# A change to a kernel

A Trainium2 kernel in raw Bass. Each change is traced through the code before it is run; then its result is given, and at the end why.

## The inputs

From the reference program:

~~~python
D_MODEL = 1024
BATCH = 1
SEQ = 256
DEPTH = 2
N_EVEN = (DEPTH + 1) // 2
N_ODD = DEPTH // 2
HEAD_DIM = 64
CONV_W = 3
A_W = D_MODEL // 2
B_W = D_MODEL - A_W
POOL_WINDOWS = (2, 4, 8, 16)
N_POOL = len(POOL_WINDOWS)
POOL_G = B_W // N_POOL
EV_IN_W = 3 * A_W + B_W
MIX_W = A_W + B_W
H_FOX = D_MODEL // (2 * HEAD_DIM)
H_MOBA = D_MODEL // (2 * HEAD_DIM)
H_ATT = H_FOX + H_MOBA
ATT_W = H_ATT * HEAD_DIM
OD_IN_W = 3 * ATT_W + H_FOX
ATTN_SCALE = HEAD_DIM ** -0.5
FOX_Q_BLOCK = 128
MOBA_BLOCK = 256
MOBA_TOPK = 3
MOBA_Q_CHUNK = 32
T5_BUCKETS = 32
T5_MAX_DIST = 128
FORGET_BIAS_INIT = 2.0
D_FF = 2816
RMS_EPS = 1e-6
DEPTH_2 = 1
N_SB_HEADS = 8
N_DIFF_HEADS = 4
N_DIFF_MAPS = 2 * N_DIFF_HEADS
SB_WIDTH = N_SB_HEADS * HEAD_DIM
DIFF_V_DIM = 2 * HEAD_DIM
DIFF_WIDTH = N_DIFF_HEADS * DIFF_V_DIM
DIFF_QK_WIDTH = N_DIFF_MAPS * HEAD_DIM
MIX_WIDTH = SB_WIDTH + DIFF_WIDTH
IN_PROJ_WIDTH = 3 * SB_WIDTH + 2 * DIFF_QK_WIDTH + DIFF_WIDTH
CONV_WIDTH = 3
PLE_DIM = 256
def setup_inputs(seed=0):
    out = dict(first_inputs(seed))
    for name, value in second_inputs(seed + 1).items():
        if name != "x":
            out[name + "_2"] = value
    return out
def setup_inputs(seed=0):
    import zlib
    import numpy as np
    out = dict(_drawn_inputs(seed))
    spreads = {}
    factors = {'ffn_conv_b': 5.917,
     'lambda_q1_2': 6.802,
     'lambda_k1_2': 5.757,
     'lambda_q2_2': 171.904,
     'g_subln_2': 2.678,
     'conv_b_2': 4.535,
     'g_ple_2': 24.791,
     'lambda_k2_2': 64.0}
    for name, (base, spread) in spreads.items():
        noise = np.random.default_rng([zlib.crc32(name.encode()), seed]).standard_normal(out[name].shape)
        drawn = base * np.exp(spread * noise) if base else spread * noise
        out[name] = jnp.asarray(drawn.astype(out[name].dtype))
    for name, factor in factors.items():
        out[name] = (out[name] * factor).astype(out[name].dtype)
    return out
~~~

## The kernel

This version passes the check below. Parts that the changes do not touch are left out, as marked.

~~~python
import math
from contextlib import ExitStack
import concourse.bass as bass
import numpy as np
from concourse import mybir
P = 128
SEQ = 256
D = 1024
DC = D // P
FF = 2816
FC = FF // P
HALF = FC // 2
HD = 64
HEADS = 8
PAIRS = 8
PLE = 256 // P
RING = 4
SLOT = HALF * P
SPAN = 3 * P
# ... lines 20 to 22 left out
BUCKETS = 32
TABLE = 512
ROWS = 2 * HEADS + 2
POOLS = 4
# ... lines 27 to 29 left out
LAMBDA_INIT = 0.8 - 0.6 * math.exp(0.0)
PHASES = [("even_in", 4, DC), ("even_out", 2, DC), ("up0", 11, DC), ("down0", 4, HALF),
          ("qkv0", 6, DC), ("out0", 2, DC), ("up1", 11, DC), ("down1", 4, HALF),
# ... lines 33 to 39 stand in the diff
           ("taps0", TAPS * FC), ("bias0", FC), ("taps1", TAPS * FC), ("bias1", FC),
           ("taps2", TAPS * 2 * FC), ("bias2", 2 * FC), ("subln", 1), ("lambdas", 4), ("gate_bias", 1), ("mid", DC)]
MID = 4
# ... lines 43 to 46 left out
def build_program(nc, streams, x_in, p_in, vectors_in, pool_in, gate_in, rel_in, onehot_in, count_in, out):
    f32, f32r = mybir.dt.float32, mybir.dt.float32r
    ALU, ACT, AX = mybir.AluOpType, mybir.ActivationFunctionType, mybir.AxisListType
# ... lines 50 to 73 left out
        return name, i + (base[name] + 1)
    EARLY_UNITS = 3
    early_units = [(base[name] + 1, s) for name in ("out0", "out1") for s in range(EARLY_UNITS)]
# ... lines 77 to 82 stand in the diff
    table_dram = nc.dram_tensor("table_dram", (ROWS, TABLE), f32, kind="Internal").ap()
    toeplitz_dram = nc.dram_tensor("toeplitz_dram", (ROWS, P, SEQ), f32, kind="Internal").ap()
    with ExitStack() as ctx:
        def sb(name, shape, dt=f32):
            return ctx.enter_context(nc.sbuf_tensor(name, shape, dt))
        def sem(name):
            return ctx.enter_context(nc.semaphore(name))
        h = sb("h", [P, DC, SEQ])
        xs = sb("xs", [P, DC, 2, SEQ], f32r)
        ys = sb("ys", [P, FC, 2, SEQ], f32r)
        ps = sb("ps", [P, PLE, 2, SEQ], f32r)
# ... lines 94 to 99 left out
        rstd = sb("rstd", [P, SEQ])
        acc = sb("acc", [P, SEQ])
# ... lines 102 to 106 left out
        ident = sb("ident", [P, P])
        ones = sb("ones", [P, P])
        neg_tri = sb("neg_tri", [P, P])
        neg_ones = sb("neg_ones", [P, P])
        ident_r = sb("ident_r", [P, P], f32r)
        not_past_r = sb("not_past_r", [P, P], f32r)
        sel = sb("sel", [P, HEADS, P], f32r)
        fcum = sb("fcum", [P, SEQ])
        neg_fcum = sb("neg_fcum", [P, 2, SEQ], f32r)
        row_max = sb("row_max", [P, 2, 4])
        row_sum = sb("row_sum", [P, 2, 4])
# ... lines 118 to 124 stand in the diff
        counts = early[:, 0:POOLS * PAD].rearrange("p (g t) -> p g t", g=POOLS)
        pool_w = early[:, 1024:1024 + POOLS * P].rearrange("p (g d) -> p g d", g=POOLS)
        p_raw = early[:, 1536:1536 + PLE * SEQ].rearrange("p (c t) -> p c t", c=PLE)
        onehot = early[0:BUCKETS + 1, 2048:2048 + TABLE]
        rel = early[0:BUCKETS + 1, 2560:2560 + ROWS]
        table = early[0:ROWS, 3072:3072 + TABLE]
        not_past = early[:, 3584:3584 + P]
        sel_raw = early[:, 4096:4096 + HEADS * P].rearrange("p (a b) -> p a b", a=HEADS)
        def slot(n, a, b):
            return work[:, n, a:b]
        def two(n, width):
            return work[:, n, 0:2 * width].rearrange("p (c t) -> p c t", c=2)
# ... lines 137 to 139 left out
        root = slot(4, 512, 768)
        mid_sum = slot(3, 512, 768)
# ... lines 142 to 149 stand in the diff
        ple_z, ple_s, ple_t = halves(0), halves(1), halves(2)
        scores_sb = [halves(0), halves(1)]
# ... lines 152 to 156 left out
        first_squares = work[:, 0:3, :].rearrange("p a b -> p (a b)")[:, 0:DC * SEQ].rearrange("p (c t) -> p c t", c=DC)
        psum = ctx.enter_context(nc.psum_tensor("psum", [P, 8, 512], f32))
        proj, aux = psum[:, 0:RING, :], psum[:, RING:2 * RING, :]
# ... lines 160 to 164 left out
        gate_bank, forget_bank = psum[0:HEADS, 7, SEQ:2 * SEQ], psum[:, 7, SEQ:SEQ + 2 * HEADS]
        EARLY = QKV_BANKS
# ... lines 167 to 172 stand in the diff
            bank = (2 if n % 2 == 0 else RING) + parity
            return psum[:, bank:bank + 1, 0:SEQ]
        mid_square = aux[:, 0:2, 0:SEQ]
# ... lines 176 to 179 left out
        pool_landed = sem("pool_landed")
# ... lines 181 to 183 left out
        units_done = sem("units_done")
        bank_read = sem("bank_read")
# ... lines 186 to 188 left out
        square_used = sem("square_used")
        stat_ready = sem("stat_ready")
        root_ready = sem("root_ready")
        mid_mean = sem("mid_mean")
        mid_root = sem("mid_root")
        yh_ready = sem("yh_ready")
        ys_ready = sem("ys_ready")
# ... lines 196 to 200 left out
        pool_step = sem("pool_step")
        dve_step = sem("dve_step")
# ... lines 203 to 208 stand in the diff
        gated = sem("gated")
        value_ready = sem("value_ready")
        inner_ready = sem("inner_ready")
        table_sum = sem("table_sum")
        table_ready = sem("table_ready")
        table_out = sem("table_out")
        toeplitz_out = sem("toeplitz_out")
# ... lines 216 to 221 stand in the diff
        fgate_log = sem("fgate_log")
        f_sums = sem("f_sums")
        f_turned = sem("f_turned")
# ... lines 225 to 259 left out
        def column(name, m):
            if isinstance(m, int):
                return vec[:, COLUMN[name] + m:COLUMN[name] + m + 1]
            return vec[:, ds(m + COLUMN[name], 1)]
        def each_quad(engine, first, end, body, steps=None, per_quad=0):
# ... lines 265 to 290 left out
        def _(sp):
# ... lines 292 to 304 left out
            for tile, source in ((counts, count_in), (pool_w, pool_in)):
                sp.dma_start(tile, source).then_inc(pool_landed, 16)
            for name, quads, _ in PHASES:
# ... lines 308 to 312 left out
                if name == "even_in":
                    load_quad(1)
                    for tile, source in ((p_raw, p_in), (onehot, onehot_in), (rel, rel_in), (gate_w[:, :, :], gate_in)):
                        sp.dma_start(tile, source).then_inc(consts_landed, 16)
# ... lines 317 to 327 left out
        def _(pool):
            steps = Steps(pool, pool_step)
            def split_phase(name, first, end):
                tiles = tiles_of[name]
                def split_quad(i):
                    q = i + base[name]
                    for s in pool_slots(name, q):
                        pool.wait_ge(hi_ready, q * RING + s + 1)
                        high, low = split_weights(q, s, tiles * P)
                        nc.gpsimd.tensor_tensor(low, raw[:, s, 0:tiles * P], high.bitcast(f32), ALU.subtract)\
                          .then_inc(lo_ready[s], 1)
                if name in ("out0", "out1"):
                    for i in range(first, end):
                        split_quad(i)
                else:
                    each_quad(pool, first, end, split_quad)
# ... lines 344 to 349 stand in the diff
            nc.gpsimd.memset(neg_tri[:, :], -1.0)
            nc.gpsimd.memset(ident[:, :], 0.0)
            steps(nc.gpsimd.memset(sel_raw, 0.0))
            split_phase("even_in", 1, 2)
# ... lines 354 to 363 stand in the diff
                    split_phase(name, 0, 1)
                if others:
                    split_phase(name, 1, quads)
            pool.wait_ge(gained, POOL_OUT)
            pool.wait_ge(last_scale, 1)
            for m in range(POOL_OUT):
                nc.gpsimd.tensor_tensor(h[:, m, :], h[:, m, :], rstd[:, :], ALU.mult).then_inc(pool_out_ready, 1)
        @block.scalar
        def _(act):
            steps = Steps(act, act_step)
            def round_unit(q, s, tiles):
                act.wait_ge(raw_landed[s], (q + 1) * 16)
                if not isinstance(q, int) or q >= 1 and (q, s) not in early_units:
                    act.wait_ge(units_done, q * RING + s - 3)
                nc.scalar.activation(split_weights(q, s, tiles * P)[0], raw[:, s, 0:tiles * P], ACT.Copy).then_inc(hi_ready, 1)
            def round_ahead(name, i, s):
                target, q = ahead(name, i, s)
                if target:
                    round_unit(q, s, tiles_of[target])
# ... lines 383 to 386 left out
            def wait_square(n, m):
                act.wait_ge(square_used, m + (DC * n - 1))
            def square_chunk(n, m, parity):
                nc.scalar.activation(squares(n, parity), h[:, ds(m, 1), :], ACT.Square).then_inc(square_ready, 1)
            def norm_chunk(n, m, parity):
                wait_square(n, m)
                nc.scalar.activation(xs[:, ds(m, 1), 0, :], h[:, ds(m, 1), :], ACT.Identity,
                                     scale=column(VECTORS[n][0], m)).then_inc(xh_ready, 1)
# ... lines 395 to 397 left out
            def norm_root(n):
                nc.scalar.preload_act_table(ACT.Sqrt)
                act.wait_ge(stat_ready, n + 1)
                if n == MID:
                    act.wait_ge(mid_mean, 1)
                    nc.scalar.activation(root, mid_sum, ACT.Sqrt).then_inc(root_ready, 1)
                    nc.scalar.activation(mid_rms, stat, ACT.Sqrt, bias=eps[:, :], scale=1.0 / D).then_inc(mid_root, 1)
                else:
                    nc.scalar.activation(root, stat, ACT.Sqrt, bias=eps[:, :], scale=1.0 / D).then_inc(root_ready, 1)
            nc.scalar.preload_act_table(ACT.Identity)
            act.wait_ge(vectors_landed, 16)
            for n in range(4):
# ... lines 410 to 412 left out
                for m in (2 * n, 2 * n + 1):
                    nc.scalar.activation(xs[:, m, 0, :], h[:, m, :], ACT.Identity, scale=column("mix0", m)).then_inc(xh_ready, 1)
                if n == 0:
                    round_unit(0, 0, DC)
# ... lines 417 to 439 stand in the diff
            act.dma_start(table_dram, table).then_inc(table_out, 16)
            def residual_out(name, n):
                def body(i):
                    for s in range(RING):
                        final = final_unit(name, i, s)
                        if not final and not is_early(name, i, s):
                            round_ahead(name, i, s)
                        act.wait_ge(bank_read, (i + base[name]) * RING + s + 1)
                        norm_chunk(n, i * RING + s, s % 2)
                        if final:
                            round_ahead(name, i, s)
                phase(name, body)
            def residual_down(name, n):
                def body(i):
                    for s in range(RING):
# ... lines 455 to 457 left out
                        if s >= 2:
                            act.wait_ge(bank_read, (i + base[name]) * RING + 2 * (s - 1))
# ... lines 460 to 463 left out
            def up(name, layer, func, chunks, both):
                taps, bias_name = f"taps{layer}", f"bias{layer}"
                def last_tap(target, padded, chunk):
                    nc.scalar.activation(target, padded[:, 2:2 + SEQ], ACT.Identity, bias=column(bias_name, chunk),
                                         scale=column(taps, chunk + 2 * chunks)).then_inc(conv_begun, 1)
                def round_product(p, c):
                    act.wait_ge(inner_ready, p + (layer * FC + 1))
                    nc.scalar.activation(ys[:, ds(p, 1), 0, :], up_a[:, c:c + 1, :], ACT.Copy).then_inc(yh_ready, 1)
                def body(i):
                    q = i + base[name]
                    begins = isinstance(i, int) and i == 0
                    for c in range(2):
# ... lines 476 to 479 left out
                        act.wait_ge(bank_read, q * RING + 2 * c + 1)
# ... lines 481 to 486 left out
                        if both:
                            act.wait_ge(bank_read, q * RING + 2 * c + 2)
# ... lines 489 to 494 left out
            def attention(layer, name, out_name):
# ... lines 496 to 513 left out
                def copy_turned(n):
# ... lines 515 to 524 left out
                    source = stick_values if order[n][0] == "stick" else turned_banks[:, :, SPAN:SPAN + P]
                    nc.scalar.activation(qkv[:, 3 * n + 2, :].rearrange("p (b d) -> p b d", b=2), source, ACT.Copy)\
                      .then_inc(turned_read, 1)
                def round_out(n):
# ... lines 529 to 533 left out
                    if n >= 2:
                        act.wait_ge(ys_ready, ys_base["att1"] + n - 1)
                    nc.scalar.activation(diff_o[n % 2], out_bank, ACT.Copy)
                    nc.scalar.activation(diff_sq, out_bank, ACT.Square).then_inc(diff_copied, 1)
                def diff_root(n):
                    act.wait_ge(diff_mean, n + 1)
                    steps(nc.scalar.activation(diff_r, diff_x, ACT.Ln))
                    nc.scalar.activation(diff_r, diff_r, ACT.Exp, scale=-0.5).then_inc(diff_guess, 1)
# ... lines 542 to 591 left out
            nc.scalar.activation(sel[:, :, :], sel_raw, ACT.Copy).then_inc(masks_rounded, 1)
# ... lines 593 to 615 left out
            for i in range(quads_of["ple"]):
                for s in range(RING):
# ... lines 618 to 626 left out
                    nc.scalar.activation(h[:, m, :], h[:, m, :], ACT.Identity, scale=column("final", m)).then_inc(gained, 1)
        @block.vector
        def _(dve):
            steps = Steps(dve, dve_step)
            def split_unit(q, s, tiles):
                dve.wait_ge(hi_ready, q * RING + s + 1)
                high, low = split_weights(q, s, tiles * P)
                nc.vector.tensor_tensor(low, raw[:, s, 0:tiles * P], high.bitcast(f32), ALU.subtract).then_inc(lo_ready[s], 1)
            def split_ahead(name, i, s):
                target, q = ahead(name, i, s)
                if target and s not in pool_slots(target, q):
                    split_unit(q, s, tiles_of[target])
# ... lines 639 to 642 left out
            def norm_low(n, m):
                dve.wait_ge(xh_ready, m + (DC * n + 1))
                nc.vector.scalar_tensor_tensor(xs[:, ds(m, 1), 1, :], h[:, ds(m, 1), :], column(VECTORS[n][0], m),
                                               xs[:, ds(m, 1), 0, :].bitcast(f32), ALU.mult, ALU.subtract).then_inc(xl_ready, 1)
            def add_square(n, m, parity):
                dve.wait_ge(square_ready, m + (DC * n + 1))
                dve.wait_ge(square_used, m + DC * n)
                if n == MID:
                    nc.vector.tensor_tensor(mid_acc[:, :], mid_acc[:, :], mid_square[:, parity, :], ALU.add)
                nc.vector.tensor_tensor(acc[:, :], acc[:, :], squares(n, parity)[:, 0, :], ALU.add).then_inc(square_used, 1)
            def norm_scale(n):
                if n == MID:
                    dve.wait_ge(stat_ready, n + 1)
                    steps(nc.vector.tensor_scalar(mid_sum, stat, EPS / D, EPS * EPS, ALU.mult, ALU.add))
                    nc.vector.scalar_tensor_tensor(mid_sum, mid_stat, 1.0 / D, mid_sum, ALU.mult, ALU.add).then_inc(mid_mean, 1)
                dve.wait_ge(root_ready, n + 1)
                steps(nc.vector.reciprocal(rstd[:, :], root))
            def scaled(out_ap, s, q):
                dve.wait_ge(units_done, q * RING + s + 1)
                return nc.vector.tensor_tensor(out_ap, proj[:, s, 0:SEQ], rstd[:, :], ALU.mult)
            def low_ys(chunk, source, name, count):
                dve.wait_ge(yh_ready, count + (ys_base[name] + 1))
                nc.vector.tensor_tensor(ys[:, chunk, 1, :], source, ys[:, chunk, 0, :].bitcast(f32), ALU.subtract)\
                  .then_inc(ys_ready, 1)
            def tap(out_ap, padded, taps, chunk, chunks, k):
                return nc.vector.scalar_tensor_tensor(out_ap, padded[:, k:k + SEQ], column(taps, chunk + k * chunks), out_ap,
                                                      ALU.mult, ALU.add)
            nc.vector.memset(ones[:, :], 1.0).then_inc(ones_ready, 1)
            nc.vector.memset(eps[:, :], EPS)
            nc.vector.memset(mid_acc[:, :], 0.0)
            steps(nc.vector.memset(lam[:, :], 0.0))
# ... lines 674 to 677 left out
            nc.vector.tensor_tensor(lam[:, 0:2], vec[:, L:L + 2], vec[:, L + 2:L + 4], ALU.mult).then_inc(lam_prod, 1)
            for m in range(DC):
# ... lines 680 to 690 stand in the diff
            steps(last)
            norm_scale(0)
            def small_work():
                A, M = COLUMN["attn2"], COLUMN["mid"]
                nc.vector.tensor_tensor(vec[:, A:A + DC], vec[:, A:A + DC], vec[:, M:M + DC], ALU.mult)
                dve.wait_ge(ph_ready, 1)
# ... lines 697 to 741 stand in the diff
                    small_work()
            def clear_acc():
                steps(nc.vector.memset(acc[:, :], 0.0))
            def residual_out(name, n):
                clear_acc()
                def body(i):
                    q = i + base[name]
                    for s in range(RING):
                        m = i * RING + s
                        dve.wait_ge(units_done, q * RING + s + 1)
                        nc.vector.tensor_tensor(h[:, ds(m, 1), :], h[:, ds(m, 1), :], unit_bank(name, i, s), ALU.add)\
                          .then_inc(bank_read, 1)
# ... lines 754 to 756 left out
                        dve.wait_ge(bank_read, q * RING + s + 1)
# ... lines 758 to 762 left out
            def residual_down(name, n):
                clear_acc()
                def body(i):
# ... lines 766 to 768 left out
                    for c in range(2):
                        m = i * 2 + c
                        dve.wait_ge(units_done, q * RING + 3 + c)
                        nc.vector.tensor_tensor(h[:, ds(m, 1), :], h[:, ds(m, 1), :], proj[:, c:c + 1, 0:SEQ], ALU.add)\
                          .then_inc(bank_read, 2)
# ... lines 774 to 776 left out
                        dve.wait_ge(bank_read, q * RING + 2 * c + 2)
# ... lines 778 to 782 left out
            def up(name, layer, chunks, both):
# ... lines 784 to 786 left out
                def product(p, c, value_unit):
# ... lines 788 to 790 left out
                    else:
                        dve.wait_ge(bank_read, value_unit)
                    nc.vector.tensor_tensor(up_a[:, c, :], up_s[:, c, :], up_v[:, c, :], ALU.mult).then_inc(inner_ready, 1)
                def low_product(p, c):
                    dve.wait_ge(yh_ready, p + (ys_base[name] + 1))
                    nc.vector.tensor_tensor(ys[:, ds(p, 1), 1, :], up_a[:, c:c + 1, :], ys[:, ds(p, 1), 0, :].bitcast(f32),
                                            ALU.subtract).then_inc(ys_ready, 1)
                def body(i):
                    q = i + base[name]
                    begins = isinstance(i, int) and i == 0
                    for c in range(2):
                        p = i * 2 + c
                        begun = (p + layer * FC) * (2 if both else 1) - (layer * FC if both else 0)
                        scaled(up_u[:, c, 2:2 + SEQ], 2 * c, q).then_inc(bank_read, 1)
# ... lines 805 to 811 left out
                        tap(up_a[:, c, :], up_u[:, c, :], taps, p, chunks, 0).then_inc(conv_ready, 1)
                        split_ahead(name, i, 2 * c)
                        scaled(up_g[:, c, 2:2 + SEQ] if both else up_v[:, c, :], 2 * c + 1, q).then_inc(bank_read, 1)
                        split_ahead(name, i, 2 * c + 1)
                        if both:
                            dve.wait_ge(conv_begun, begun + 2)
                            steps(tap(up_v[:, c, :], up_g[:, c, :], taps, p + FC, chunks, 1))
                            tap(up_v[:, c, :], up_g[:, c, :], taps, p + FC, chunks, 0).then_inc(value_ready, 1)
# ... lines 820 to 825 left out
            def attention(layer, name, out_name):
                order = pairs[layer]
                def read_out(u):
                    dve.wait_ge(units_done, base[name] * RING + u + 1)
                    nc.vector.tensor_tensor(qkv[:, u, :], qkv_bank(u), rstd[:, :], ALU.mult).then_inc(bank_read, 1)
                def split_next(u):
                    split_ahead(name, u // RING, u % RING)
                def logits(n):
# ... lines 834 to 846 left out
                    first = steps.mark(nc.vector.scalar_tensor_tensor(e[:, :, 0:P], S[:, :, 0:P], HD ** -0.5, b[:, :, P:SEQ],
# ... lines 848 to 1018 left out
        def _(pe):
# ... lines 1020 to 1081 left out
            def attention(layer, name, out_name, n_norm):
                order = pairs[layer]
                q0 = base[name]
                def qkv_unit(u):
                    read = q0 * RING + (0 if u == EARLY else u - QKV_BANKS + 1)
                    unit(q0 + u // RING, u % RING, qkv_bank(u), from_xs, ALL, read=read).then_inc(units_done, 1)
                def values(n, b, a, z):
                    return qkv[:, 3 * n + 2, b * P + a:b * P + z]
                def scores(n):
                    N = PAIRS * layer + n
                    kind, c = order[n]
                    pe.wait_ge(bank_read, q0 * RING + 3 * n + 2)
# ... lines 1094 to 1127 left out
                def turn(n):
                    N = PAIRS * layer + n
                    pe.wait_ge(bank_read, q0 * RING + max(3 * n + 3, EARLY + 1))
                    if n >= 1:
                        pe.wait_ge(turned_read, N)
                    for b in range(2):
                        target = stick_values[:, b, :] if order[n][0] == "stick" else turned_banks[:, b, SPAN:SPAN + P]
# ... lines 1135 to 1151 left out
                def weigh(n):
                    N = PAIRS * layer + n
                    kind = order[n][0]
                    if n == 0:
                        pe.wait_ge(root_ready, n_norm + 1)
# ... lines 1157 to 1162 left out
                    else:
                        pe.wait_ge(ys_ready, ys_base[f"att{layer}"] + n)
# ... lines 1165 to 1174 left out
                def diff_squares(n):
                    pe.wait_ge(diff_copied, n + 1)
                    nc.tensor.matmul(diff_stat, ones[:, :], diff_sq, start=True, stop=True).then_inc(diff_sum, 1)
# ... lines 1178 to 1181 left out
                if layer == 0:
                    pe.wait_ge(root_ready, n_norm + 1)
# ... lines 1184 to 1208 left out
                def out_unit(s, tiles, **flags):
                    ready = (lambda t: pe.wait_ge(ys_ready, ys_base[f"att{layer}"] + t + 1)) if s == 0 else None
# ... lines 1211 to 1234 left out
                    out_unit(3, most, stop=False)
                for s in range(RING):
                    out_unit(s, range(DC - 1, DC), start=False).then_inc(units_done, 1)
# ... lines 1238 to 1246 stand in the diff
                    for w, part in ((0, 0), (0, 1), (1, 0)):
                        last = nc.tensor.matmul(gate_bank, gate_s[:, w, t, :], xs[:, t, part, :],
                                                start=t == 0 and w + part == 0, stop=t == DC - 1 and w == 1)
                last.then_inc(fgate_sum, 1)
# ... lines 1251 to 1263 stand in the diff
                    if j == 0 and s < 2:
                        continue
# ... lines 1266 to 1281 stand in the diff
            pe.wait_ge(masks_rounded, 1)
            attention(0, "qkv0", "out0", 2)
            from_norm("up1", 3)
            down_phase("down1", "up1")
            attention(1, "qkv1", "out1", 4)
# ... lines 1287 to 1289 left out
            for i in range(quads_of["ple"]):
                q = i + base["ple"]
                for s in range(RING):
                    if i == 0 and s == 3:
                        pe.wait_ge(root_ready, 7)
                    pe.wait_ge(lo_ready[s], q + 1)
                    pe.wait_ge(bank_read, slot_read(q, s))
# ... lines 1297 to 1302 left out
                    unit(q, s, slot_bank(s), from_xs, ALL, ready=ready, read=slot_read(q, s)).then_inc(units_done, 1)
                    if i == 0 and s == 0:
                        statistics(6)
            pe.wait_ge(square_used, DC * 8 - 1)
            pe.wait_ge(bank_read, total * RING)
            nc.tensor.matmul(stat, ones[:, :], acc[:, :], start=True, stop=False)
            pe.wait_ge(square_ready, DC * 8)
            nc.tensor.matmul(stat, ones[:, :], squares(7, (DC - 1) % 2)[:, 0, :], start=False, stop=True).then_inc(stat_ready, 1)
def weight_units(w, order, split=1):
    tiles = w.reshape(-1, P, w.shape[1] // P, P).transpose(2, 1, 0, 3)[order]
    m, _, k, _ = tiles.shape
    return np.ascontiguousarray(tiles.reshape(m, P, split, k // split, P).transpose(0, 2, 1, 3, 4)).reshape(m * split, P, -1)
def channel_columns(v):
    return np.ascontiguousarray(v.reshape(-1, P).T)
def distance_bucket():
# ... lines 1318 to 1323 left out
    rows[bucket, np.arange(TABLE)] = 1.0
    rows[BUCKETS, dist < 0] = NEG
    return rows
def kernel(**inputs):
    import concourse.bacc as bacc
    from concourse.bass_utils import run_bass_kernel_spmd as run
    a = {k: np.asarray(v) for k, v in inputs.items()}
    arrays = {}
    even_order = [c + j for j in range(4) for c in (12, 4, 8, 0)]
    up_order = [c for p in range(FC) for c in (p, FC + p)]
# ... lines 1334 to 1341 stand in the diff
        arrays[f"down{layer}"] = np.ascontiguousarray(
            weight_units(w_down, natural, split=2).reshape(DC // 2, 2, 2, P, HALF * P).transpose(0, 2, 1, 3, 4)).reshape(2 * DC, P, -1)
    late_pairs = [*range(4, 8), *range(4)]
    arrays["qkv0"] = weight_units(a["od_w_in"][0][:, :3 * D], [part * DC + c for c in late_pairs for part in range(3)])
    arrays["out0"] = weight_units(a["od_w_out"][0][late_first], natural)
    arrays["qkv1"] = weight_units(a["w_in_2"][0], [kind + 4 * part + c for kind in (12, 0) for c in range(4) for part in range(3)])
    arrays["out1"] = weight_units(a["w_o_2"][0][late_first], natural)
    arrays["ple"] = np.concatenate([weight_units(a["w_ple_gate_2"][0], natural), weight_units(a["w_ple_proj_2"][0], natural)], axis=2)
    lambdas = np.zeros((P, 4), np.float32)
# ... lines 1351 to 1367 left out
    rel = np.zeros((BUCKETS + 1, ROWS), np.float32)
    rel[:BUCKETS, :HEADS], rel[:BUCKETS, HEADS:2 * HEADS] = a["rel_bias"], a["rel_bias_2"]
    rel[BUCKETS] = 1.0
    arrays["rel"] = rel
    arrays["onehot"] = distance_bucket()
    window = np.array([2 << g for g in range(POOLS)])[:, None]
# ... lines 1374 to 1384 left out
~~~

## The check

Each version is built for the chip and then run in the instruction-level simulator with its race detector on. The run must end, and the outputs must be finite and agree with the reference within bounds. A version can fail by a data race, a semaphore race, a deadlock, NaN or inf, wrong values, a read of memory that it has not written, or a refusal by the build. The simulator fills memory that was never written with NaN and refuses most reads of bytes that still belong to an earlier tile.

## Change 1, to the kernel above

~~~diff
--- before.py
+++ after.py
@@ -33,7 +33,7 @@
           ("qkv1", 6, DC), ("out1", 2, DC), ("up2", 11, DC), ("down2", 4, HALF),
           ("ple", 2, DC + PLE)]
 POOL_SLOTS = {name: ((), ()) for name, _, _ in PHASES}
-POOL_SLOTS |= {"even_in": ((2,), (0, 2)), "even_out": ((0, 2), ()), "out0": ((0, 2), ()), "out1": ((0, 2), ())}
+POOL_SLOTS |= {"even_in": ((2,), ()), "out0": ((0, 2), ()), "out1": ((0, 2), ())}
 POOL_SLOTS |= {name: ((), (0, 2)) for name in ("up0", "up1", "up2")}
 VECTORS = [("mix0", DC), ("ffn0", DC), ("mix1", DC), ("ffn1", DC), ("attn2", DC), ("ffn2", DC),
            ("ple", DC), ("final", DC), ("even_taps", TAPS * 4), ("pool_scale", POOLS),
@@ -77,6 +77,8 @@
     def is_early(name, i, s):
         return isinstance(i, int) and (base[name] + i + 1, s) in early_units
     def pool_slots(name, q):
+        if (name, q) == ("even_in", 1):
+            return (2,)
         return POOL_SLOTS[name][0 if isinstance(q, int) and q == base[name] else 1]
     def final_unit(name, i, s):
         return isinstance(i, int) and i == quads_of[name] - 1 and s == RING - 1
@@ -118,7 +120,7 @@
         row_inv = sb("row_inv", [P, 2, 4])
         row_forget = sb("row_forget", [P, 2, HEADS])
         diff = sb("diff", [P, 4, SEQ])
-        lam = sb("lam", [P, 8])
+        lam = sb("lam", [P, 10])
         eps = sb("eps", [P, 1])
         PAD = 16
         early = qkv[:, :, :].rearrange("p c t -> p (c t)")
@@ -142,8 +144,8 @@
         mid_rms = bias[:, HEADS, :]
         pool_u, pool_a, pool_b = slot(0, 0, PAD + SEQ), slot(0, 272, 272 + PAD + SEQ), slot(1, 0, PAD + SEQ)
         even_cv = slot(1, 272, 272 + TAPS - 1 + SEQ)
-        even_c, even_a, even_b = slot(2, 0, SEQ), slot(2, 256, 512), slot(2, 512, 768)
-        even_y, even_p = slot(3, 0, SEQ), slot(3, 256, 512)
+        even_c, even_b = slot(2, 0, SEQ), slot(2, 512, 768)
+        pool_raw, rstd_squared = slot(3, 256, 512), slot(4, 0, SEQ)
         up_u, up_g = two(0, TAPS - 1 + SEQ), two(1, TAPS - 1 + SEQ)
         up_s = two(3, SEQ)
         gate_z, gate_l = work[0:HEADS, 3, 0:SEQ], work[0:HEADS, 3, 256:512]
@@ -167,6 +169,7 @@
         def qkv_bank(u):
             return turned_banks[:, 0, 0:SEQ] if u == EARLY else psum[:, u % QKV_BANKS, 0:SEQ]
         up_a, up_v = aux[:, 0:2, 0:SEQ], aux[:, 2:4, 0:SEQ]
+        even_z, even_y, pool_y = aux[:, 0, 0:SEQ], aux[:, 1, 0:SEQ], aux[:, 2, 0:SEQ]
         def squares(n, parity):
             if n == 7:
                 return last_square[:, parity:parity + 1, :]
@@ -203,6 +206,9 @@
         act_step = sem("act_step")
         pooled_in = sem("pooled_in")
         pooled = sem("pooled")
+        z_scaled = sem("z_scaled")
+        window_sums = sem("window_sums")
+        windowed = sem("windowed")
         even_ready = sem("even_ready")
         conv_begun = sem("conv_begun")
         conv_ready = sem("conv_ready")
@@ -216,6 +222,7 @@
         bias_landed = sem("bias_landed")
         lam_prod = sem("lam_prod")
         lam_sum = sem("lam_sum")
+        lam_kept = sem("lam_kept")
         lam_exp = sem("lam_exp")
         fgate_sum = sem("fgate_sum")
         fgate_in = sem("fgate_in")
@@ -344,6 +351,16 @@
             def pick(out_ap, compare, fill, at, pattern, per_row):
                 return nc.gpsimd.affine_select(out=out_ap, in_=out_ap, compare_op=compare, fill=fill, base=at, pattern=pattern,
                                                channel_multiplier=per_row)
+            def window_sum(j):
+                pool.wait_ge(z_scaled, j + 1)
+                width, source = 1, pool_u
+                for target in (pool_a, pool_b, pool_a, pool_b)[:j + 1]:
+                    steps(nc.gpsimd.tensor_tensor(target[:, PAD:PAD + SEQ], source[:, PAD:PAD + SEQ],
+                                                  source[:, PAD - width:PAD - width + SEQ], ALU.add))
+                    width, source = 2 * width, target
+                if j == 0:
+                    pool.wait_ge(pool_landed, 2 * 16)
+                nc.gpsimd.tensor_tensor(source[:, PAD:2 * PAD], source[:, PAD:2 * PAD], counts[:, j, :], ALU.mult).then_inc(window_sums, 1)
             split_phase("even_in", 0, 1)
             nc.gpsimd.memset(neg_ones[:, :], -1.0)
             nc.gpsimd.memset(not_past, 0.0)
@@ -354,10 +371,12 @@
             pick(ident[:, :], ALU.not_equal, 1.0, 0, [[-1, P]], 1)
             pick(neg_tri[:, :], ALU.is_ge, 0.0, 0, [[-1, P]], 1)
             pick(not_past, ALU.is_gt, NEG, 0, [[1, P]], -1)
-            split_phase("even_in", 2, 3)
+            window_sum(0)
             steps(pick(sel_raw, ALU.not_equal, HD ** 0.5, 0, [[-1, HEADS], [0, P]], 1))
-            split_phase("even_in", 3, 4)
+            window_sum(1)
             pick(sel_raw, ALU.not_equal, HD ** 0.5, -HD, [[-1, HEADS], [0, P]], 1).then_inc(masks_ready, 1)
+            window_sum(2)
+            window_sum(3)
             for name, quads, _ in PHASES[1:]:
                 first, others = POOL_SLOTS[name]
                 if first:
@@ -417,23 +436,30 @@
             round_unit(0, 2, DC)
             nc.scalar.activation(first_squares, h[:, :, :], ACT.Square).then_inc(square_ready, DC)
             round_unit(0, 3, DC)
+            def copy_pooled(j):
+                act.wait_ge(units_done, RING * j + 1)
+                nc.scalar.activation(pool_raw, proj[:, 0, 0:SEQ], ACT.Copy).then_inc(pooled_in, 1)
+            copy_pooled(0)
             round_ahead("even_in", 0, 0)
             norm_root(0)
             def side_input():
                 act.wait_ge(consts_landed, 4 * 16)
                 nc.scalar.activation(gate_s[:, 0, :, :], gate_w[:, :, :], ACT.Copy)
                 nc.scalar.activation(ps[:, :, 0, :], p_raw, ACT.Copy).then_inc(ph_ready, 1)
-                act.wait_ge(lam_sum, 1)
-                nc.scalar.activation(lam[:, 2:4], aux[:, 1, 0:2], ACT.Exp).then_inc(lam_exp, 1)
+                act.wait_ge(lam_kept, 1)
+                nc.scalar.activation(lam[:, 2:4], lam[:, 8:10], ACT.Exp).then_inc(lam_exp, 1)
             def round_ys(chunk, source, scale=1.0, func=ACT.Copy):
                 nc.scalar.activation(ys[:, chunk, 0, :], source, func, scale=scale).then_inc(yh_ready, 1)
             for j in range(quads_of["even_in"]):
-                for s in range(1 if j == 0 else 0, RING):
+                if j:
+                    copy_pooled(j)
+                    round_ahead("even_in", j, 0)
+                for s in range(1, RING):
                     round_ahead("even_in", j, s)
-                act.wait_ge(pooled, j + 1)
-                round_ys(2 * j, aux[:, 0, 0:SEQ], scale=column("pool_scale", j), func=ACT.Identity)
                 act.wait_ge(even_ready, j + 1)
-                round_ys(2 * j + 1, even_y)
+                round_ys(2 * j, even_y)
+                act.wait_ge(windowed, j + 1)
+                round_ys(2 * j + 1, pool_y, scale=column("pool_scale", j), func=ACT.Identity)
                 if j == 2:
                     side_input()
             act.wait_ge(table_ready, 1)
@@ -680,11 +706,17 @@
                 norm_low(0, m)
                 if m == 1:
                     split_unit(0, 0, DC)
+                    dve.wait_ge(lam_sum, 1)
+                    nc.vector.tensor_copy(lam[:, 8:10], aux[:, 1, 0:2]).then_inc(lam_kept, 1)
                 if m == 5:
                     split_unit(0, 1, DC)
             dve.wait_ge(square_ready, DC)
-            nc.vector.tensor_reduce(acc[:, :], first_squares.rearrange("p c t -> p t c"), AX.X, ALU.add).then_inc(square_used, DC)
+            for half in (4, 2):
+                steps(nc.vector.tensor_tensor(first_squares[:, 0:half, :], first_squares[:, 0:half, :],
+                                              first_squares[:, half:2 * half, :], ALU.add))
+            nc.vector.tensor_tensor(acc[:, :], first_squares[:, 0, :], first_squares[:, 1, :], ALU.add).then_inc(square_used, DC)
             split_unit(0, 3, DC)
+            split_ahead("even_in", 0, 0)
             dve.wait_ge(square_used, DC)
             for padded, width in ((pool_u, PAD), (pool_a, PAD), (pool_b, PAD), (even_cv, TAPS - 1)):
                 last = nc.vector.memset(padded[:, 0:width], 0.0)
@@ -697,45 +729,42 @@
                 nc.vector.tensor_tensor(gate_s[:, 1, :, :], gate_w[:, :, :], gate_s[:, 0, :, :].bitcast(f32), ALU.subtract)
                 nc.vector.tensor_tensor(ps[:, :, 1, :], p_raw, ps[:, :, 0, :].bitcast(f32), ALU.subtract).then_inc(ps_ready, 1)
                 dve.wait_ge(table_sum, 1)
-                nc.vector.tensor_copy(table, aux[0:ROWS, 2, :]).then_inc(table_ready, 1)
+                nc.vector.tensor_copy(table, aux[0:ROWS, 3, :]).then_inc(table_ready, 1)
                 dve.wait_ge(lam_exp, 1)
                 steps(nc.vector.tensor_tensor(lam[:, 4:5], lam[:, 3:4], lam[:, 2:3], ALU.subtract))
                 nc.vector.tensor_scalar(lam[:, 5:6], lam[:, 4:5], -LAMBDA_INIT, None, ALU.add)
                 nc.vector.tensor_scalar(lam[:, 6:7], column("subln", 0), SUBLN_KEEP, None, ALU.mult)
+            steps(nc.vector.tensor_tensor(rstd_squared, rstd[:, :], rstd[:, :], ALU.mult))
             for j in range(quads_of["even_in"]):
-                scaled(pool_u[:, PAD:PAD + SEQ], 0, j).then_inc(bank_read, 1)
-                dve.wait_ge(bank_read, RING * j + 1)
-                window, source = 1, pool_u
-                for target in (pool_a, pool_b, pool_a, pool_b)[:j + 1]:
-                    steps(nc.vector.tensor_tensor(target[:, PAD:PAD + SEQ], source[:, PAD:PAD + SEQ],
-                                                  source[:, PAD - window:PAD - window + SEQ], ALU.add))
-                    window, source = 2 * window, target
-                if j == 0:
-                    dve.wait_ge(pool_landed, 2 * 16)
-                steps(nc.vector.tensor_tensor(source[:, PAD:2 * PAD], source[:, PAD:2 * PAD], counts[:, j, :], ALU.mult))
-                if j >= 1:
-                    dve.wait_ge(pooled, j)
-                nc.vector.scalar_tensor_tensor(even_p, source[:, PAD:PAD + SEQ], 1.0 / window, pool_u[:, PAD:PAD + SEQ],
-                                               ALU.mult, ALU.subtract).then_inc(pooled_in, 1)
-                split_ahead("even_in", j, 0)
-                scaled(even_c, 1, j).then_inc(bank_read, 1)
+                dve.wait_ge(units_done, RING * j + 2)
+                dve.wait_ge(pooled_in, j + 1)
+                nc.vector.tensor_tensor(even_c, proj[:, 1, 0:SEQ], rstd_squared, ALU.mult).then_inc(bank_read, 2)
+                if j:
+                    split_ahead("even_in", j, 0)
                 split_ahead("even_in", j, 1)
-                scaled(even_a, 2, j).then_inc(bank_read, 1)
+                dve.wait_ge(pooled, j + 1)
+                nc.vector.tensor_tensor(pool_u[:, PAD:PAD + SEQ], even_z, rstd[:, :], ALU.mult).then_inc(z_scaled, 1)
+                dve.wait_ge(units_done, RING * j + 3)
+                dve.wait_ge(bank_read, RING * j + 2)
+                nc.vector.tensor_tensor(even_cv[:, 2:2 + SEQ], proj[:, 2, 0:SEQ], even_c, ALU.mult).then_inc(bank_read, 1)
+                dve.wait_ge(bank_read, RING * j + 3)
+                steps(nc.vector.tensor_scalar(even_y, even_cv[:, 2:2 + SEQ], column("even_taps", j + 2 * 4), None, ALU.mult))
+                steps(tap(even_y, even_cv, "even_taps", j, 4, 1))
+                steps(tap(even_y, even_cv, "even_taps", j, 4, 0))
                 split_ahead("even_in", j, 2)
-                dve.wait_ge(bank_read, RING * j + 3)
-                steps(nc.vector.tensor_tensor(even_cv[:, 2:2 + SEQ], even_c, even_a, ALU.mult))
-                steps(nc.vector.tensor_scalar(even_a, even_cv[:, 2:2 + SEQ], column("even_taps", j + 2 * 4), None, ALU.mult))
-                steps(tap(even_a, even_cv, "even_taps", j, 4, 1))
-                steps(tap(even_a, even_cv, "even_taps", j, 4, 0))
                 scaled(even_b, 3, j).then_inc(bank_read, 1)
                 dve.wait_ge(bank_read, RING * j + 4)
-                nc.vector.tensor_tensor(even_y, even_a, even_b, ALU.mult).then_inc(even_ready, 1)
+                nc.vector.tensor_tensor(even_y, even_y, even_b, ALU.mult).then_inc(even_ready, 1)
+                dve.wait_ge(window_sums, j + 1)
+                sums = pool_b if j % 2 else pool_a
+                nc.vector.scalar_tensor_tensor(pool_y, sums[:, PAD:PAD + SEQ], 1.0 / (2 << j), pool_u[:, PAD:PAD + SEQ],
+                                               ALU.mult, ALU.subtract).then_inc(windowed, 1)
                 if j < quads_of["even_in"] - 1:
                     split_ahead("even_in", j, 3)
-                dve.wait_ge(yh_ready, 2 * j + 1)
-                nc.vector.scalar_tensor_tensor(ys[:, 2 * j, 1, :], aux[:, 0, 0:SEQ], column("pool_scale", j),
-                                               ys[:, 2 * j, 0, :].bitcast(f32), ALU.mult, ALU.subtract).then_inc(ys_ready, 1)
-                low_ys(2 * j + 1, even_y, "even_in", 2 * j + 1)
+                low_ys(2 * j, even_y, "even_in", 2 * j)
+                dve.wait_ge(yh_ready, 2 * j + 2)
+                nc.vector.scalar_tensor_tensor(ys[:, 2 * j + 1, 1, :], pool_y, column("pool_scale", j),
+                                               ys[:, 2 * j + 1, 0, :].bitcast(f32), ALU.mult, ALU.subtract).then_inc(ys_ready, 1)
                 if j == quads_of["even_in"] - 1:
                     split_ahead("even_in", j, 3)
                 if j == 2:
@@ -1238,9 +1267,8 @@
                 out_rest(out_name)
             def tables():
                 pe.wait_ge(consts_landed, 4 * 16)
-                nc.tensor.matmul(aux[0:ROWS, 2, :], rel, onehot, start=True, stop=True).then_inc(table_sum, 1)
-                pe.wait_ge(lam_prod, 1)
-                nc.tensor.matmul(aux[:, 1, 0:2], ones[:, :], lam[:, 0:2], start=True, stop=True).then_inc(lam_sum, 1)
+                pe.wait_ge(root_ready, 1)
+                nc.tensor.matmul(aux[0:ROWS, 3, :], rel, onehot, start=True, stop=True).then_inc(table_sum, 1)
             def forget_gates():
                 pe.wait_ge(ps_ready, 1)
                 for t in range(DC):
@@ -1251,13 +1279,15 @@
             pe.wait_ge(ones_ready, 1)
             for _ in range(WARM_UP):
                 nc.tensor.matmul(aux[:, 1, 0:P], ones[:, :], ones[:, :], start=True, stop=True)
+            pe.wait_ge(lam_prod, 1)
+            nc.tensor.matmul(aux[:, 1, 0:2], ones[:, :], lam[:, 0:2], start=True, stop=True).then_inc(lam_sum, 1)
             def pool_product(j):
                 pe.wait_ge(pooled_in, j + 1)
                 if j == 0:
                     pe.wait_ge(pool_landed, 2 * 16)
                 else:
-                    pe.wait_ge(ys_ready, 2 * j - 1)
-                nc.tensor.matmul(aux[:, 0, 0:SEQ], pool_w[:, j, :], even_p, start=True, stop=True).then_inc(pooled, 1)
+                    pe.wait_ge(z_scaled, j)
+                nc.tensor.matmul(even_z, pool_w[:, j, :], pool_raw, start=True, stop=True).then_inc(pooled, 1)
             begin(0, (0, 1), slot_bank, lambda s: None, from_xs, lambda t: pe.wait_ge(xl_ready, t + 1), late=2)
             for j in range(quads_of["even_in"]):
                 for s in range(RING):
@@ -1266,16 +1296,15 @@
                     unit(j, s, slot_bank(s), from_xs, ALL, read=slot_read(j, s)).then_inc(units_done, 1)
                     if j == 0 and s == 2:
                         statistics(0)
-                    if j == 1 and s == 0:
-                        pool_product(0)
-                if j >= 1:
-                    pool_product(j)
-                if j == 1:
-                    tables()
+                    if s == (1 if j else 3):
+                        pool_product(j)
+                    if j == 2 and s == 0:
+                        tables()
             q = base["even_out"]
             begin(q, (0, 1), slot_bank, lambda s: slot_read(q, s), from_ys, lambda t: pe.wait_ge(ys_ready, t + 1), late=2)
             quad_of("even_out", from_ys)(0, (2, 3))
             out_rest("even_out")
+            pe.wait_ge(table_ready, 1)
             from_norm("up0", 1)
             down_phase("down0", "up0")
             pe.wait_ge(masks_ready, 1)
@@ -1334,8 +1363,8 @@
     late_first = np.r_[D // 2:D, 0:D // 2]
     natural = list(range(DC))
     arrays["even_in"] = weight_units(a["ev_w_in"][0], even_order)
-    pool_first = np.arange(D).reshape(2, D // 2 // P, P)[::-1].transpose(1, 0, 2).reshape(-1)
-    arrays["even_out"] = weight_units(a["ev_w_out"][0][pool_first], natural)
+    by_turns = np.arange(D).reshape(2, D // 2 // P, P).transpose(1, 0, 2).reshape(-1)
+    arrays["even_out"] = weight_units(a["ev_w_out"][0][by_turns], natural)
     for layer, (w_up, w_down) in enumerate(((a["ffn_w_in"][0], a["ffn_w_out"][0]), (a["ffn_w_in"][1], a["ffn_w_out"][1]),
                                             (a["w_up_2"][0], a["w_down_2"][0]))):
         arrays[f"up{layer}"] = weight_units(w_up, up_order)
~~~

### Trace

1. The hunks in order:
- `POOL_SLOTS` and `pool_slots`: Pool keeps even_in slot 2 for q=0 and q=1, and even_out loses its Pool splits.
- `lam` grows to 10 columns.
- `even_c`, `even_b`, `pool_raw` and `rstd_squared` sit in work slots 2, 3 and 4. `even_z`, `even_y` and `pool_y` sit in banks 4, 5 and 6.
- New semaphores: `z_scaled`, `window_sums`, `windowed`, `lam_kept`.
- Pool: `window_sum(0..3)` replaces the splits of quads 2 and 3.
- ScalarE: `copy_pooled`, a reordered even_in loop, and an exp that reads `lam[:, 8:10]`.
- VectorE: a lam copy, tree sums, an earlier `split_ahead("even_in", 0, 0)`, a new loop body.
- TensorE: table in bank 7, lam product early, pool product before the windows.
- Host: `by_turns`.

2. Is every weight unit split exactly once? Quad 0: VectorE takes 0, 1, 3 and Pool takes 2. Quad 1: VectorE splits (1,0) before the loop and (1,1), (1,3) in trip 0; it skips (1,2), which `split_phase("even_in", 1, 2)` does. Quads 2 and 3 give `()`, so VectorE does all four; even_out likewise, from trip 3. The `if j:` guard prevents a second (1,0). This needs q=1 to be a Python int on Pool. `each_quad` is left out; the old first-quad test needed an int for the range 0 to 1, and nothing printed shows 1 to 2 being different. A small residue stays here.

3. Does `lo_ready[2]` mix producers unsafely? Pool makes 1 and 2, VectorE makes 3. VectorE's (2,2) waits `hi_ready` 11, whose rounding waits `units_done` 7, reached only after unit (1,2) consumed value 2. The increments are ordered.

4. Can the start deadlock? ScalarE runs `copy_pooled(0)` (`units_done` 1), rounds (1,0) (`units_done` 1), then waits `stat_ready`. TensorE runs units (0,0), (0,1), (0,2), then `statistics(0)`. VectorE increments `square_used` before `split_unit(0,3)` and the (1,0) split, which needs `hi_ready` 5. VectorE's early wait on `lam_sum` at m=1 depends on a matmul placed before `begin`, itself waiting on `lam_prod`, issued before the norm loop. No cycle forms.

5. Trip 0: TensorE runs unit (0,3), then `pool_product(0)` on `pooled_in` 1 and `pool_landed`. VectorE has `units_done` 2 and `pooled_in` 1, raises `bank_read` to 2, waits `hi_ready` 6 for (1,1), then `pooled` 1, and sets `z_scaled` 1. Pool reaches `window_sum(0)` after splitting (1,2), which needs `hi_ready` 7; ScalarE rounds it on `units_done` 3, before any wait on the conv. `window_sums` 1, `windowed` 1, then `yh_ready` 1 and 2 follow.

6. Trip 1: TensorE stops at `pool_product(1)`, after units (1,0) and (1,1), for `pooled_in` 2. ScalarE gets there after `even_ready` 1 and `windowed` 1, which need only quad 0 and `pooled` 1. (2,0) is rounded at `units_done` 5 and (2,2) at 7, after `pool_product(1)`. VectorE's `split_ahead(…, 1, 2)` waits `hi_ready` 11, reachable. Trip 3: (4,3) waits `units_done` 16; unit (3,3) needs the split from trip 2 and `bank_read` 12, both earlier.

7. Is bank 0 rewritten while ScalarE reads it? The increment by 2 follows `dve.wait_ge(pooled_in, j + 1)`, so unit (j+1,0), gated by `slot_read`, comes after the copy. The jump from 0 to 2 meets a threshold of 1 only after both reads.

8. Can `pool_raw` be overwritten under the matmul? `copy_pooled(j)` follows ScalarE's `windowed` j, which follows `window_sums`, `z_scaled` and `pooled` j. `even_z` is rewritten only after `z_scaled` j. Both close.

9. Cross-engine use of `pool_u`, `pool_a`, `pool_b`: the zeroed pads are written by VectorE before `steps(last)`, and Pool waits on a later VectorE increment. Pool's chain uses `steps`, satisfying the Trainium skill's GPSIMD warning that consecutive Pool instructions are no barrier. VectorE reads the sums after `window_sums`, and Pool's next overwrite needs the next `z_scaled`, issued behind that read. The last target is a, b, a, b for j = 0 to 3, matching `j % 2`; widths reach 2, 4, 8, 16, matching `2 << j`.

10. PSUM banks: VectorE finishes `even_y` (bank 5) before `even_ready`; ScalarE reads it while VectorE may write `pool_y` in bank 6; `low_ys` reads bank 5 after `yh_ready` 2j+1, and bank 6 is reread after 2j+2. The Trainium skill's PSUM page warns that two engines in one bank and quadrant collide; these waits separate them. Each VectorE instruction has at most one PSUM tensor input, outputs are 4-byte, and Pool's operands are all SBUF.

11. The table fills bank 7 at j=2, s=0. `stat`'s bank is left out; the added `root_ready` wait covers its reader, and `table_ready` precedes `from_norm`. Norm-1 squares use banks 4 and 5 only after even_out units, whose inputs require all `ys_ready`.

12. VectorE read-after-write: `rstd_squared` has `steps`; `even_c` is fenced by `bank_read` 4j+2, `even_cv` by 4j+3, `even_b` by 4j+4; the taps have `steps`. `lam[:, 8:10]` is written before `lam_kept`, after the memset.

13. Values: c·rstd²·a equals (c·rstd)(a·rstd). The pool matrix mixes channels while rstd, counts and windows act on tokens, so they commute; `pool_scale` still comes last. Chunk 2j is now conv and 2j+1 pool, and `by_turns` orders the rows the same way. The tree sum adds all eight chunks.

14. No fault follows from the printed lines. The riskiest new access is Pool's window chain in buffers shared with VectorE, closed by `z_scaled` and `dve.wait_ge(window_sums, j + 1)`. The residue is the unseen `each_quad`. The forecast is a pass.

Verdict before the run: it passes the check (chance of passing: 83 in 100).

### Result

The version passed the check. It also gave the right result on a Trainium2 chip.

## Why change 1 passed

A near version failed with a data race:

~~~text
PsumBankConflict: PSUM bank conflict (core 0): PE WRITE(psum) and the earlier DVE READ(psum) both use PSUM bank 4, partitions 0-31, and nothing orders them: the earlier instruction is DVE instruction #40 and engine PE is only synchronized with DVE instructions through #38.
Prior Instruction I-2371 : DVE TensorTensor wait:S[yh_ready]>=1 out=[dt.float32r@ys_set+256:[[11264, 128], [1, 256]]] in=[dt.float32@psum_set+2304:[[4096, 128], [1, 256]], dt.float32@ys_set:[[11264, 128], [1, 256]]] op=AluOpType.subtract  update:S[ys_ready]++1
[cut]
~~~

From that version to this one (the hunks that bear on the fault; 6 others are left out):

~~~diff
--- before.py
+++ after.py
@@ -170,5 +170,5 @@
             return turned_banks[:, 0, 0:SEQ] if u == EARLY else psum[:, u % QKV_BANKS, 0:SEQ]
         up_a, up_v = aux[:, 0:2, 0:SEQ], aux[:, 2:4, 0:SEQ]
-        even_z, even_y, pool_y = aux[:, 0, 0:SEQ], aux[:, 0, SEQ:2 * SEQ], aux[:, 1, SEQ:2 * SEQ]
+        even_z, even_y, pool_y = aux[:, 0, 0:SEQ], aux[:, 1, 0:SEQ], aux[:, 2, 0:SEQ]
         def squares(n, parity):
             if n == 7:
@@ -706,4 +707,6 @@
                 if m == 1:
                     split_unit(0, 0, DC)
+                    dve.wait_ge(lam_sum, 1)
+                    nc.vector.tensor_copy(lam[:, 8:10], aux[:, 1, 0:2]).then_inc(lam_kept, 1)
                 if m == 5:
                     split_unit(0, 1, DC)
@@ -1265,7 +1268,6 @@
             def tables():
                 pe.wait_ge(consts_landed, 4 * 16)
-                nc.tensor.matmul(aux[0:ROWS, 2, :], rel, onehot, start=True, stop=True).then_inc(table_sum, 1)
-                pe.wait_ge(lam_prod, 1)
-                nc.tensor.matmul(aux[:, 1, 0:2], ones[:, :], lam[:, 0:2], start=True, stop=True).then_inc(lam_sum, 1)
+                pe.wait_ge(root_ready, 1)
+                nc.tensor.matmul(aux[0:ROWS, 3, :], rel, onehot, start=True, stop=True).then_inc(table_sum, 1)
             def forget_gates():
                 pe.wait_ge(ps_ready, 1)
~~~

The weak place is bank 4. TensorE rewrites `even_z` there every quad, while VectorE and ScalarE handle results in neighbouring banks. The rule comes from the PSUM page of the Trainium skill and the message: two engines must not use one bank and quadrant unordered, even at disjoint columns.

Here `even_z, even_y, pool_y = aux[:, 0, 0:SEQ], aux[:, 1, 0:SEQ], aux[:, 2, 0:SEQ]` leaves only `even_z` in bank 4. VectorE's only read of it increments `z_scaled`, and `pe.wait_ge(z_scaled, j)` precedes the next write.

The near version put `even_y` at `aux[:, 0, SEQ:2 * SEQ]`. The message's read at psum offset 2304 is 4·512 + 256, that half of bank 4; with `wait:S[yh_ready]>=1` it is the subtraction of `low_ys` for j = 0. The TensorE instruction is cut from the message: likely `pool_product(1)`. Its `pooled_in` 2 comes through ScalarE after `windowed` 1, likely VectorE #38, so #40 stays unordered.

The move claims banks 5 and 6, so the other hunks clear them: the lambda sums go early into `lam[:, 8:10]`, and the table goes to bank 7.

The trace in hindsight. The forecast was right. Steps 8 and 10 decided it: `even_z` is rewritten only after `z_scaled` j, and `even_y` and `pool_y` sit in banks 5 and 6 behind their waits.

Step 6 is false in "which need only quad 0 and `pooled` 1": `even_ready` 1 is issued behind VectorE's split of (1,1), which needs `hi_ready` 6, and `windowed` 1 behind Pool's split of (1,2), which needs `hi_ready` 7. Besides their loads, those roundings wait only `units_done` 2 and 3, so no cycle follows. Step 5 puts `yh_ready` 1 after `windowed` 1, but ScalarE's first rounding needs only `even_ready` 1, which VectorE raises before it waits `window_sums`; nothing turns on it.

Steps 2, 7 and 11 rested on left-out lines: `each_quad`, `slot_read` and the bank of `stat`. The pass settles these doubts for this build and for the chip run.

To carry over. When a change moves intermediate results into PSUM, list for each bank every other engine's last access, read or write, and the next TensorE write, disjoint columns included, and check that the waits before the write cover each of those accesses.
